# A change to a kernel

A Trainium2 kernel in Tile. Each change is traced through the code before it is run; then its result is given, and at the end why.

## The inputs

From the reference program:

~~~python
D_MODEL = 1024
BATCH = 1
SEQ = 256
DEPTH = 2
GRID_W = 64
CTX_LEN = 256
N_EVEN = (DEPTH + 1) // 2
N_ODD = DEPTH // 2
EPS = 1e-6
POOL_WINDOWS = (2, 4, 8, 16)
POOL_GROUPS = len(POOL_WINDOWS)
POOL_GROUP_DIM = D_MODEL // 16
POOL_DIM = POOL_GROUPS * POOL_GROUP_DIM
HEAD_DIM = 128
N_Q_HEADS = 6
N_KV_HEADS = 2
Q_PER_KV = N_Q_HEADS // N_KV_HEADS
ATTN_DIM = N_Q_HEADS * HEAD_DIM
KV_DIM = N_KV_HEADS * HEAD_DIM
ROPE_THETA = 10000.0
Q_BLOCK = 128
MIX_WIDTH = POOL_DIM + ATTN_DIM
IN_A_WIDTH = POOL_DIM + ATTN_DIM + 2 * KV_DIM
D_INNER = 2 * D_MODEL
SSM_HEAD_DIM = 64
SSM_HEADS = D_INNER // SSM_HEAD_DIM
SSM_GROUPS = 4
HEADS_PER_GROUP = SSM_HEADS // SSM_GROUPS
D_STATE = 128
D_CONV = 4
SSD_CHUNK = 128
CONV_DIM = D_INNER + 2 * SSM_GROUPS * D_STATE
IN_C_WIDTH = D_INNER + CONV_DIM + 2 * SSM_HEADS
D_FF = 2816
FFN_CONV = 3
kernel_name = "hybrid_pool_attn_ssd_convffn_dit"
~~~

The reference program's inputs, by name, type and shape:

~~~text
x: float32 [1, 256, 1024]
c: float32 [1, 1024]
ctx: float32 [1, 256, 1024]
c_ctx: float32 [1024]
ada_w: float32 [2, 1024, 6144]
ada_b: float32 [2, 6144]
norm_w: float32 [2, 4, 1024]
attn_w_in: float32 [1, 1024, 1536]
pool_w: float32 [1, 4, 64, 64]
pool_scale: float32 [1, 256]
q_gain: float32 [1, 128]
k_gain: float32 [1, 128]
attn_w_out: float32 [1, 1024, 1024]
ssm_w_in: float32 [1, 1024, 5184]
ssm_conv_w: float32 [1, 3072, 4]
ssm_conv_b: float32 [1, 3072]
ssm_A_log: float32 [1, 2, 32]
ssm_dt_bias: float32 [1, 2, 32]
ssm_D: float32 [1, 32]
ssm_norm_w: float32 [1, 2048]
ssm_w_out: float32 [1, 2048, 1024]
ffn_w_up: float32 [2, 1024, 5632]
ffn_conv_w: float32 [2, 5632, 3]
ffn_conv_b: float32 [2, 5632]
ffn_w_down: float32 [2, 2816, 1024]
~~~

## The kernel

This version passes the check below. Parts that the changes do not touch are left out, as marked.

~~~python
from contextlib import ExitStack
import numpy as np
import concourse.bass as bass
import concourse.tile as tile
from concourse import mybir
from concourse._compat import with_exitstack
F32 = mybir.dt.float32
F32R = mybir.dt.float32r
AF = mybir.ActivationFunctionType
ALU = mybir.AluOpType
AX = mybir.AxisListType
PSUM = bass.MemoryType.PSUM
DRAM = bass.MemoryType.DRAM
P = 128
D = 1024
KD = 8
SEQ = 256
EPS = 1e-6
HD = 128
FF = 2816
KF = 22
LAT = (0, 1)
CTX = (2, 3)
class Lay:
    def __init__(self):
        self.at = {}
        self.n = 0
    def add(self, name, cols):
        self.at[name] = (self.n, cols)
        self.n += cols
def _layout(items):
    lay = Lay()
    for n, c in items:
        lay.add(n, c)
    return lay
L_ID = _layout([("ident", 128), ("cond", 16), ("nw00", 8), ("nw02", 8), ("nw10", 8), ("nw12", 8)])
L_AT = _layout([("cos", 256), ("sin", 256), ("qg", 128), ("qgs", 128), ("kg", 128), ("kgs", 128),
                ("psc", 2), ("poolw", 256)])
L_FF = _layout([("cw0", 132), ("cb0", 44), ("cw1", 132), ("cb1", 44)])
L_SS = _layout([("tri", 640), ("cw", 96), ("cb", 24), ("D", 16), ("nw", 16), ("dtb", 64), ("alog", 64)])
def host_arrays(inp):
# ... lines 42 to 44 left out
    def fm(v):
        return v.reshape(-1, P).T
    def bc(v):
        return np.broadcast_to(v.reshape(1, -1), (P, v.size))
    def up(w):
        n = w.shape[1] // P
        return np.ascontiguousarray(w.reshape(KD, P, n, P).transpose(2, 1, 0, 3).reshape(n, P, D))
    def mv(w):
        nk, nh = w.shape[0] // P, w.shape[1] // 512
        return np.ascontiguousarray(w.reshape(nk // 2, 2, P, nh, 512).transpose(3, 0, 2, 1, 4).reshape(nh, nk // 2, P, D))
# ... lines 55 to 95 left out
    rows = SEQ // 64
    row = np.repeat(np.arange(rows, dtype=f), 64)
    col = np.tile(np.arange(64, dtype=f), rows)
# ... lines 99 to 106 left out
    for gi, wd in enumerate((2, 4, 8, 16)):
# ... lines 108 to 113 left out
    for gi in range(4):
# ... lines 115 to 124 left out
def tile_backbone(ctx: ExitStack, tc: tile.TileContext, ins, out, dbg=None):
    nc = tc.nc
    V, A, G, T = nc.vector, nc.scalar, nc.gpsimd, nc.tensor
    def in_order(*engines):
        return tc.manual_schedule(engines={e.engine for e in engines})
    keep = tc.keep_in_program_order
    dbg = dbg or {}
    cp = ctx.enter_context(tc.tile_pool(name="cp", bufs=1))
    wp = ctx.enter_context(tc.tile_pool(name="wp", bufs=4))
    hp = ctx.enter_context(tc.tile_pool(name="hp", bufs=1))
    rp = ctx.enter_context(tc.tile_pool(name="rp", bufs=5))
    tp = ctx.enter_context(tc.tile_pool(name="tp", bufs=14))
    sp = ctx.enter_context(tc.tile_pool(name="sp", bufs=4))
    pp = ctx.enter_context(tc.tile_pool(name="pp", bufs=5, space=PSUM))
    pa = ctx.enter_context(tc.tile_pool(name="pa", bufs=2, space=PSUM))
    dp = ctx.enter_context(tc.tile_pool(name="dp", bufs=2, space=DRAM))
    def bank():
        return pp.tile([P, 512], F32, tag="b", name="bank")
    def bank_c():
        return pa.tile([P, 512], F32, tag="c", bufs=1, name="bankc")
    def bank_a():
        return pa.tile([P, 512], F32, tag="a", bufs=2, name="banka")
    class Filler:
        def __init__(self):
            self.q = []
        def add(self, gen):
            self.q.append(gen)
        def step(self, us):
            while us > 0 and self.q:
                try:
                    us -= next(self.q[0])
                except StopIteration:
                    self.q.pop(0)
        def drain(self):
            self.step(1e9)
    fl = Filler()
    def big(shape, dt, name):
        return rp.tile(shape, dt, tag="r16", name=name)
    def tmp(shape, dt=F32, name="tmp"):
        return tp.tile(shape, dt, tag="t2", name=name)
    def tmq(shape, dt=F32):
        return tp.tile(shape, dt, tag="t1", bufs=6, name="tmq")
    pid = cp.tile([P, L_ID.n], F32, tag="pid", name="pid")
    nc.sync.dma_start(out=pid, in_=ins["pid"])
    def pidv(n):
        o, c = L_ID.at[n]
        return pid[:, o:o + c]
    ident = pidv("ident")
    X = []
    for t in range(4):
        X.append(cp.tile([P, D], F32, tag=f"x{t}", name=f"x{t}"))
    def load_x(t):
        nc.sync.dma_start(out=X[t], in_=ins["x" if t < 2 else "ctx"][(t % 2) * P:(t % 2 + 1) * P, :])
    load_x(0)
    load_x(1)
    mh = cp.tile([P, 8], F32, tag="mh", name="mh")
    G.memset(mh, -0.5)
    pff = cp.tile([P, L_FF.n], F32, tag="pff", name="pff")
    def ffv(n):
        o, c = L_FF.at[n]
        return pff[:, o:o + c]
    def wload(src):
        raw = wp.tile([P, D], F32, tag="wr", bufs=4, name="wr")
        nc.sync.dma_start(out=raw, in_=src)
        return raw
    def ada_raw():
        return wp.tile([P, D], F32, tag="wr", bufs=4, name="ar")
    def wsplit(src, dst=None, pin=False):
        raw = wload(src)
        hi = dst[0] if dst else wp.tile([P, D], F32R, tag="wh", bufs=4, name="wh")
        a = A.activation(out=hi, in_=raw, func=AF.Copy)
        if pin:
            keep(a)
        lo = dst[1] if dst else wp.tile([P, D], F32R, tag="wl", bufs=4, name="wl")
        V.tensor_tensor(out=lo, in0=raw, in1=hi.bitcast(F32), op=ALU.subtract)
        return hi, lo
    def mm3(ps, a, b, start, stop, pin=False):
        m = T.matmul(ps, a[0], b[0], start=start, stop=False)
        if pin:
            keep(m)
        T.matmul(ps, a[0], b[1], start=False, stop=False)
        T.matmul(ps, a[1], b[0], start=False, stop=stop)
    sc = cp.tile([P, KD, 2, 16], F32, tag="sc", name="sc")
    c2 = sp.tile([P, 2, KD], F32, tag="c2", bufs=1, name="c2")
    A.activation(out=c2, in_=pidv("cond").rearrange("p (s k) -> p s k", s=2), func=AF.Silu)
    V.tensor_copy(sc, c2.rearrange("p s k -> p k s").unsqueeze(3).to_broadcast([P, KD, 2, 16]))
    def ada_mm(ps, k, raws, o, n, last):
        for j in range(4):
            T.matmul(ps[32 * j:32 * j + 32, o:o + n], sc[:, k].rearrange("p a b -> p (a b)"), raws[j],
                     start=(k == 0), stop=last, skip_group_check=True, tile_position=(0, 32 * j))
    def ada_first(l):
        ps = bank_c()
        for half in range(2):
            more = big([P, 4, D], F32, "adaw")
            for k in range(KD):
                raw = more[:, k // 2] if k % 2 else ada_raw()
                src = ins["ada_w"][k * P:(k + 1) * P, 0:2 * D].rearrange("p (c f) -> p c f", c=2)
                nc.sync.dma_start(out=raw.rearrange("p (c f) -> p c f", c=2), in_=src[:, :, half * 512:half * 512 + 512])
                ada_mm(ps, k, [raw[:, j * 256:(j + 1) * 256] for j in range(4)], half * 256, 256, k == KD - 1)
                if k == KD - 2:
                    bt = tmp([P, 256])
                    nc.sync.dma_start(out=bt, in_=ins["ada_b"][0, :, half * 256:half * 256 + 256])
                yield 0.5
            sb = tmp([P, 256])
# ... lines 229 to 232 left out
            for s in range(2):
                if half == 0:
                    mod_tile(f"S{l}a{s}")
                    mod_tile(f"G{l}a{s}")
                col = lambda c0: pt[:, 0:2, c0:c0 + 33:32].rearrange("p q u -> p u q")
                kk = lambda t: t[:, 4 * half:4 * half + 4].rearrange("p (u q) -> p u q", u=2)
                V.tensor_copy(kk(mods[f"S{l}a{s}"]), col(16 * s))
                V.scalar_tensor_tensor(out=kk(mods[f"G{l}a{s}"]), in0=col(64 + 16 * s), scalar=1.0, in1=kk(pidv(f"nw{l}0")),
                                       op0=ALU.add, op1=ALU.mult)
            yield 0.0
    def ada_sum(u, w):
        ps = bank_c()
        for k in range(0, KD, 2048 // (4 * w)):
            raws = [ada_raw() for _ in range(2)]
            for h in range(2):
                if w == 512:
                    src = ins["ada_w"][k * P:(k + 1) * P, u * 2048 + h * D:u * 2048 + (h + 1) * D]
                else:
                    src = ins["ada_w"][(k + h) * P:(k + h + 1) * P, u * 2048:u * 2048 + D]
                nc.sync.dma_start(out=raws[h], in_=src)
            if w == 512:
                ada_mm(ps, k, [raws[j // 2][:, (j % 2) * 512:(j % 2) * 512 + 512] for j in range(4)], 0, 512, k == KD - 1)
            else:
                for h in range(2):
                    ada_mm(ps, k + h, [raws[h][:, j * 256:j * 256 + 256] for j in range(4)], 0, 256, k + h == KD - 1)
            if k + 2048 // (4 * w) == KD:
                bt = tmp([P, w])
                nc.sync.dma_start(out=bt, in_=ins["ada_b"][u, :, 0:w])
            yield 0.95
        sb = tmp([P, w])
        V.tensor_tensor(out=sb, in0=ps[:, :w], in1=bt, op=ALU.add)
        yield 0.1
        pt = bank_c().rearrange("p (q c) -> p q c", q=4)
        for q in range(w // P):
            T.transpose(pt[:, q, :], sb[:, q * P:(q + 1) * P], ident)
        return sb, pt
    class Dots:
        ORDER = [(0, 0), (0, 1), (0, 2), (0, 3), (1, 0), (1, 1), (1, 2), (0, 4), (0, 5), (0, 6)]
        def __init__(self, pool):
            self.pool, self.gen, self.owed = pool, self.run(), -1.0
            self.cbs = {s: self.cond(s, hp.tile([P, D], F32, tag=f"gw{s}", bufs=1, name="gw")) for s in range(2)}
            self.pda = cp.tile([P, 80], F32, tag="pda", name="pda")
            nc.sync.dma_start(out=self.pda, in_=ins["pda"])
            self.gc = cp.tile([P, P], F32, tag="gc", name="gc")
            G.memset(self.gc, 0.0)
            self.late = []
        def cond(self, s, cb):
            keep(G.dma_start(out=cb, in_=ins["cc"][s].partition_broadcast(P)))
            return cb
        def wt(self):
            return self.pool.tile([P, D], F32, tag="wt", bufs=3, name="wt")
        def run(self):
            for s, p in self.ORDER:
                if p in (0, 4):
                    cb = self.cond(s, self.wt()) if p else self.cbs.pop(s)
                    keep(A.activation(out=cb, in_=cb, func=AF.Silu))
                shift = {1: f"S1a{s}", 4: "S1f0"}.get(p)
                dst = mod_tile(shift) if shift else sp.tile([P, 8], F32, tag="dots", bufs=4, name="dots")
                for k in range(KD):
                    wt = self.wt()
                    keep(G.dma_start(out=wt, in_=ins["ada_wt"][p * KD + k]))
                    keep(V.tensor_tensor_reduce(out=wt, in0=wt, in1=cb, scale=1.0, scalar=self.pda[:, p * KD + k:p * KD + k + 1],
                                                op0=ALU.mult, op1=ALU.add, accum_out=dst[:, k:k + 1]))
                    if k == 3:
                        self.turn()
                    yield
                if p in (2, 5):
                    n, w = (f"G1a{s}", "nw10") if p == 2 else ("G1f0", "nw12")
                    V.scalar_tensor_tensor(out=mod_tile(n), in0=dst, scalar=1.0, in1=pidv(w), op0=ALU.add, op1=ALU.mult)
                elif not shift:
                    i, o, n = {0: (s, 56, f"0f{s}"), 3: (2, 64, "1a0"), 6: (3, 72, "1f0")}[p]
                    V.tensor_tensor(out=self.gc[:, 32 * i:32 * i + 8], in0=dst, in1=self.pda[:, o:o + 8], op=ALU.mult)
                    self.late.append((i, n))
        def turn(self):
            if not self.late:
                return
            pt = bank_c()[:, :P]
            T.transpose(pt, self.gc, ident)
            for i, n in self.late:
                r = slice(32 * i, 32 * i + 8)
                row = tmq([P, P])
                A.activation(out=row[r], in_=pt[r], func=AF.Copy)
                dt = dp.tile([8, P], F32, tag=f"gd{n}", bufs=1, name="gd")
                G.dma_start(out=dt, in_=row[r])
                gws[n] = dt
            self.late = []
        def step(self, n):
            self.owed += n
            while self.owed >= 1.0:
                self.owed -= 1.0
                next(self.gen, None)
        def drain(self):
            for _ in self.gen:
                pass
            self.turn()
    dots = []
    mods = {}
    def mod_tile(n):
        t = cp.tile([P, 8], F32, tag="m" + n, name="m" + n)
        mods[n] = t
        return t
    gws = {}
    def gate_rows(sb, streams, n):
        nr = tmp([P, 512])
        nc.sync.dma_start(out=nr[0:64], in_=ins["nrow0"])
        gt = tmp([P, 512])
        r = slice(0, 64)
        V.tensor_tensor(out=gt[r], in0=sb[r], in1=nr[r], op=ALU.mult)
        for s in streams:
            dt = dp.tile([2, 512], F32, tag=f"gd{n}{s}", bufs=1, name="gd")
            for j in range(2):
                p0 = 32 * j + 16 * s
                G.dma_start(out=dt[j:j + 1, :], in_=gt[p0:p0 + 1, :])
            gws[f"{n}{s}"] = dt
    def gate_load(n, s, slot):
        w = hp.tile([P, D], F32, tag=f"gw{slot}", bufs=1, name="gw")
        G.dma_start(out=w, in_=gws[f"{n}{s}"].rearrange("a b -> (a b)").partition_broadcast(P))
        gws[f"{n}{s}"] = w
    def unit(u):
# ... lines 352 to 355 left out
        for s in range(2):
            if u == 1:
                c0 = 64 + 16 * s
                V.tensor_copy(mod_tile(f"S0f{s}").rearrange("p (j q) -> p j q", j=2),
                              pt[:, :, c0:c0 + 33:32].rearrange("p q j -> p j q"))
            else:
                V.scalar_tensor_tensor(out=mod_tile(f"G0f{s}").rearrange("p (j q) -> p j q", j=4),
# ... lines 363 to 366 left out
    def rsqrt(ss):
        n = ss.shape[1]
        r = sp.tile([P, n], F32, tag="rs", bufs=8, name="rs")
        G.tensor_tensor(out=r, in0=ss, in1=mh[:, :n], op=ALU.pow)
        return r
    BF16 = mybir.dt.bfloat16
    side = []
    def aside(n=1):
        for _ in range(n):
            if side:
                next(side[0], None)
    def normed(x):
        s2 = sp.tile([P, 2], F32, tag="ss2", bufs=8, name="ss2")
        xn = [tmp([P, 512]) for _ in range(2)]
        A.activation(out=xn[0], in_=x[:, 0:512], func=AF.Square, scale=1.0 / 32.0, accum_out=s2[:, 0:1])
        V.tensor_tensor_reduce(out=xn[1], in0=x[:, 512:1024], in1=x[:, 512:1024], scale=1.0 / D, scalar=EPS, op0=ALU.mult,
                               op1=ALU.add, accum_out=s2[:, 1:2])
        ss = sp.tile([P, 1], F32, tag="ss", bufs=8, name="ss")
        V.tensor_tensor(out=ss, in0=s2[:, 0:1], in1=s2[:, 1:2], op=ALU.add)
# ... lines 386 to 390 left out
    def make_h(tiles, h, gain, shift, base, stage=None, fill=(0.0, 0.0), stops=(), full=None):
        n = len(tiles) * P
        q = 512 // n
        xn = [normed(X[t]) for t in tiles]
        fl.step(fill[0])
        pss = [bank().rearrange("p (k t) -> p k t", k=q) for _ in range(KD // q)]
        for i, x in enumerate(xn):
            for k in range(KD):
                T.transpose(pss[k // q][:, k % q, i * P:(i + 1) * P], x[k // 4][:, (k % 4) * P:(k % 4 + 1) * P], ident)
            if i == 0:
                fl.step(fill[1])
        src = [pss[k // q][:, k % q] for k in range(KD)]
        if stage is not None:
            for kk in range(4):
                A.activation(out=stage[:, 2 * kk:2 * kk + 2, base:base + 256], in_=pss[kk], func=AF.Copy)
            src = [stage[:, k, base:base + 256] for k in range(KD)]
        yield
        for k in range(KD):
            if k in stops:
                yield
            g, sh = mods[gain][:, k:k + 1], mods[shift][:, k:k + 1]
            hi, lo = (a[:, k, base:base + n] for a in h)
            ht = full[k // 4][:, k % 4] if full else tmq([P, n])
            if k % 2 == 0:
                A.activation(out=hi, in_=src[k], func=AF.Identity, scale=g, bias=sh)
                V.tensor_scalar(out=ht, in0=src[k], scalar1=g, scalar2=sh, op0=ALU.mult, op1=ALU.add)
            else:
                A.activation(out=ht, in_=src[k], func=AF.Identity, scale=g, bias=sh)
                A.activation(out=hi, in_=ht, func=AF.Copy)
            V.tensor_tensor(out=lo, in0=ht, in1=hi.bitcast(F32), op=ALU.subtract)
    def run(*gens):
        for gen in gens:
            for _ in gen:
                pass
    def act_tiles(n):
        return big([P, KD, 512], F32R, n + "h"), big([P, KD, 512], F32R, n + "l")
    class Resid:
        def __init__(self, t, gate, pre=None):
            self.t, self.pre, self.gate = t, pre, gate
            self.gw = gws[gate + ("0" if t < 2 else "1")]
            self.s2 = sp.tile([P, 2], F32, tag="rss2", bufs=8, name="rss2")
            self.ys = {}
        def half(self, i, ps):
            y = tmp([P, 512])
            last = len(self.ys) == 1
            A.activation(out=tmq([P, 512], BF16) if last else y, in_=ps, func=AF.Square,
                         scale=self.pre[1] if self.pre else 1.0 / 32.0, accum_out=self.s2[:, i:i + 1])
            gw = self.gw[:, i * 512:(i + 1) * 512]
            if self.pre:
                V.scalar_tensor_tensor(out=y, in0=ps, scalar=self.pre[0], in1=gw, op0=ALU.mult, op1=ALU.mult)
            else:
                V.tensor_tensor(out=y, in0=ps, in1=gw, op=ALU.mult)
            self.ys[i] = y
            if not last:
                return
            ss = sp.tile([P, 1], F32, tag="ss", bufs=8, name="ss")
            V.tensor_scalar(out=ss, in0=self.s2[:, 0:1], scalar1=self.s2[:, 1:2], scalar2=EPS, op0=ALU.add, op1=ALU.add)
            r = rsqrt(ss)
            aside()
            x = X[self.t]
            for j, yy in sorted(self.ys.items()):
                xj = x[:, j * 512:(j + 1) * 512]
                V.scalar_tensor_tensor(out=xj, in0=yy, scalar=r, in1=xj, op0=ALU.mult, op1=ALU.add)
            if self.gate in dbg:
                nc.sync.dma_start(out=dbg[self.gate][self.t * P:(self.t + 1) * P, :], in_=x)
    def down(name, act, nk, groups, gate, pre=None, lead=2, room=None, tick=None, end=None, pre_acts=0):
        src = ins[name]
        tiles = [t for g in groups for t in g]
        res = {}
        nkp = nk // 2
        class Acts:
            def __init__(self, g):
                self.c0, self.n, self.a = g[0] * P, len(g) * P, {}
            def __call__(self, k):
                q = 4 if self.n == P else 1
                k0 = k - k % q
                if k0 not in self.a:
                    self.a[k0] = act(k0, min(q, nk - k0), self.c0, self.n)
                return [a[:, k - k0] for a in self.a[k0]]
        def prod(pss, w, k, g, ak, pin=False):
            wk = [a[:, (k % 2) * 512:(k % 2) * 512 + 512] for a in w]
            for i, t in enumerate(g):
                mm3(pss[t], [a[:, i * P:(i + 1) * P] for a in ak], wk, k == 0, k == nk - 1, pin)
        ws = {}
        def ahead(i):
            if i not in ws and i < 2 * nkp:
                ws[i] = wsplit(src[i // nkp, i % nkp], spare.pop(0) if i >= nkp + 4 and spare else None, pin=i >= nkp)
        both = Acts(tiles)
        spare = []
        def first():
            pss = {t: (bank_a if len(tiles) == 2 or t in CTX else bank)() for t in tiles}
            acts = both
            for kp in range(nkp):
                ahead(kp)
                for k in (2 * kp, 2 * kp + 1):
                    ak = acts(k)
                    if k % 2 == 0:
                        ahead(kp + 1)
                    prod(pss, ws[kp], k, tiles, ak)
                    yield 0.65 * len(tiles)
                del ws[kp]
            first.pss = pss
        def second():
            def halves():
                for t in tiles:
                    res[t] = Resid(t, gate, pre(t) if pre else None)
                    res[t].half(0, first.pss[t])
            pss = {t: bank() for t in groups[0]}
            if room:
                spare.extend(room())
            acts = [Acts(g) for g in groups]
            def part(gi, kp):
                g = groups[gi]
                for k in (2 * kp, 2 * kp + 1):
                    prod(pss, ws[nkp + kp], k, g, acts[gi](k), tick is not None)
                    yield 0.65 * len(g)
            def rest():
                for kp in range(nkp - lead, nkp):
                    yield from part(1, kp)
            ahead(nkp)
            for step in range(nkp):
                ahead(nkp + step + 1)
                if tick:
                    tick()
                if step == 1:
                    halves()
                    pss.update({t: bank() for t in groups[1]})
                run(part(0, step))
                if step >= lead:
                    run(part(1, step - lead))
            if end:
                end()
            for k in range(nk - 2 * lead, min(nk, nk - 2 * lead + pre_acts)):
                acts[1](k)
            for t in groups[0]:
                res[t].half(1, pss[t])
            fl.add(rest())
            yield groups[0]
            fl.drain()
            for t in groups[1]:
                res[t].half(1, pss[t])
            yield groups[1]
        first.split = lambda n: [both(k) for k in range(n)]
        return first, second
    def attention():
        with ExitStack() as es:
            ap_ = es.enter_context(tc.tile_pool(name="at", bufs=1))
            pat = ap_.tile([P, L_AT.n], F32, tag="pat", name="pat")
            def pv(n):
                o, c = L_AT.at[n]
                return pat[:, o:o + c]
            stage = big([P, KD, 512], F32, "stage")
            h = act_tiles("h0")
            ws0 = []
            u0 = unit(0)
            lat = make_h(LAT, h, "G0a0", "S0a0", 0, stage, stops=(4,))
            cx = make_h(CTX, h, "G0a1", "S0a1", 256, stage, stops=(4,))
            next(lat)
            for _ in range(3):
                next(u0)
            load_x(2)
            load_x(3)
            next(cx)
            for _ in range(6):
                next(u0)
            ws0 += [wsplit(ins["w_in"][0, kp]) for kp in range(2)]
            next(lat)
            next(cx)
            run(u0)
            ws0 += [wsplit(ins["w_in"][0, kp]) for kp in range(2, 4)]
            run(lat)
            nc.sync.dma_start(out=pat, in_=ins["pat"])
            nc.sync.dma_start(out=pff, in_=ins["pff"])
            run(cx)
            rope = {}
            for n in ("k", "q"):
                rc = ap_.tile([P, 2, P], F32, tag=n + "rc", name=n + "rc")
                rs = ap_.tile([P, 2, P], F32, tag=n + "rs", name=n + "rs")
# ... lines 569 to 572 left out
                rope[n] = (rc, rs)
            kq = [big([P, 8, 512], F32R, f"kq{i}") for i in range(2)]
            kT = [a[:, 0:2] for a in kq]
            qT = [a[:, 2:8] for a in kq]
            vs = ap_.tile([P, 4, 256], F32, tag="vs", name="vs")
            def heads(ps, t, nh, kind, dst, h0):
# ... lines 579 to 581 left out
                ss = sp.tile([P, 4], F32, tag="ss4", bufs=4, name="ss4")
# ... lines 583 to 601 left out
                else:
                    V.tensor_tensor(out=ro[:, :nh], in0=qn[:, :nh],
                                    in1=pv(kind + "g").unsqueeze(1).to_broadcast([P, nh, P]), op=ALU.mult)
                def turn():
                    pt = bank().rearrange("p (h t) -> p h t", h=4)
                    for i in range(nh):
                        T.transpose(pt[:, i], ro[:, i], ident)
                    o = slice(t * P, (t + 1) * P)
                    A.activation(out=dst[0][:, h0:h0 + nh, o], in_=pt[:, :nh], func=AF.Copy)
                    V.tensor_tensor(out=dst[1][:, h0:h0 + nh, o], in0=pt[:, :nh],
                                    in1=dst[0][:, h0:h0 + nh, o].bitcast(F32), op=ALU.subtract)
                return turn
            def chunk(c):
                ws = ws0 if c == 0 else wnext + [wsplit(ins["w_in"][1, kp]) for kp in range(1, 4)]
                return lambda k, a, b: [w[:, (k % 2) * 512 + a:(k % 2) * 512 + b] for w in ws[k // 2]]
            def col(a, t):
                return [x[:, t * P:(t + 1) * P] for x in a]
            turn = None
            wnext = []
            ada1, ada2 = unit(1), unit(2)
            def ada_step(a):
                next(a, None)
            for c in range(2):
                wk = chunk(c)
                pss = [(bank_a, bank)[t % 2]() for t in range(4)] if c == 0 else []
                for t, ps in enumerate(pss):
                    for k in range(4):
                        mm3(ps, [a[:, k, t * P:(t + 1) * P] for a in h], wk(k, 0, 512), k == 0, False)
# ... lines 630 to 644 left out
            padded, pooled = [], []
            def last_chunk(turn):
                ws2 = [wsplit(ins["w_in"][2, kp]) for kp in range(4)]
                wk = lambda k, a, b: [w[:, (k % 2) * 512 + a:(k % 2) * 512 + b] for w in ws2[k // 2]]
# ... lines 649 to 691 left out
            def pool_out(m):
                ps = bank()
                T.matmul(ps, pv("poolw").rearrange("p (m o) -> p m o", m=2)[:, m], pooled[m].rearrange("p s t -> p (s t)"),
                         start=True, stop=True)
                o, _ = L_AT.at["psc"]
                pf = tmp([P, 512])
                V.tensor_scalar(out=pf, in0=ps, scalar1=pat[:, o + m:o + m + 1], scalar2=None, op0=ALU.mult)
                hi, lo = mixes[m][:, 0, 3], mixes[m][:, 1, 3]
                A.activation(out=hi, in_=pf, func=AF.Copy)
                V.tensor_tensor(out=lo, in0=pf, in1=hi.bitcast(F32), op=ALU.subtract)
            scale = HD ** -0.5
            class Att:
                def __init__(self, t, g):
                    self.t, self.g = t, g
                    self.keys = slice(0, 512) if t < 2 else slice(256, 512)
                    self.nkt = 4 if t < 2 else 2
                def scores(self):
                    t, g, nk = self.t, self.g, self.nkt * P
                    self.pe = []
                    for i in range(3):
# ... lines 712 to 714 left out
                        mx = sp.tile([P, 1], F32, tag="mx", bufs=8, name="mx")
# ... lines 716 to 718 left out
                        sm = sp.tile([P, 1], F32, tag="sm", bufs=8, name="sm")
# ... lines 720 to 722 left out
                        self.pe.append(e)
                def turn(self):
                    self.pts = []
                    for kt in range(self.nkt):
                        pt = bank()
                        for i in range(3):
                            T.transpose(pt[:, i * P:(i + 1) * P], self.pe[i][:, kt * P:(kt + 1) * P], ident)
                        sb = tmp([P, 384])
                        if kt % 2 == 0:
                            V.tensor_copy(sb, pt[:, :384])
                        else:
                            A.activation(out=sb, in_=pt[:, :384], func=AF.Copy)
                        self.pts.append(sb)
                def values(self):
                    t, g = self.t, self.g
                    kt0 = 0 if t < 2 else 2
                    po = bank()
                    for kt in range(self.nkt):
                        T.matmul(po[:, :384], vs[:, kt0 + kt, g * P:(g + 1) * P], self.pts[kt], start=(kt == 0),
                                 stop=(kt == self.nkt - 1))
                    pov = po[:, :384].rearrange("p (h t) -> p h t", h=3)
                    d0, d1 = (mixes[g][:, i, 0:3, t * P:(t + 1) * P] for i in range(2))
                    A.activation(out=d0, in_=pov, func=AF.Copy)
                    V.tensor_tensor(out=d1, in0=pov, in1=d0.bitcast(F32), op=ALU.subtract)
            order = [(2, 0, 0), (3, 0, 1), (4, 0, 2), (5, 1, 0), (6, 1, 1), (7, 1, 2), (0, 0, 3), (1, 1, 3)]
            res = {}
            def out_split(half):
                return [wsplit(ins["w_out"][half, kp]) for kp in range(4)]
            def out_prod(half, ws, t, bk):
                ps = bk()
                for n, (k, m, i) in enumerate(order):
                    mm3(ps, [mixes[m][:, j, i, t * P:(t + 1) * P] for j in range(2)],
                        [w[:, (k % 2) * 512:(k % 2) * 512 + 512] for w in ws[k // 2]], n == 0, n == 7)
                    yield 0.65
                if t not in res:
                    res[t] = Resid(t, "0a")
                res[t].half(half, ps)
# ... lines 760 to 788 left out
            for i in range(2, 8):
# ... lines 790 to 795 left out
                ada_step(ada2)
                fl.step(1.8)
                atts[i].turn()
                fl.step(1.8)
                atts[i].values()
                if i == 2:
                    pool_out(0)
                    pool_out(1)
                if i in (2, 3):
                    fl.add(out_prod(0, ws, i - 2, bank_a))
                if i == 5:
                    ws1 = out_split(1)
# ... lines 808 to 812 left out
            fl.add(out_prod(1, ws1, 3, bank_a))
            fl.step(1.0)
            ws = out_split(0)
            fl.add(out_prod(0, ws, 2, bank_a))
            fl.add(out_prod(0, ws, 3, bank_a))
            yield LAT
            fl.drain()
            yield CTX
    def dump_fm(n, a):
        for i in range(2):
            for k in range(KD):
                nc.sync.dma_start(out=dbg[n][i, k * P:(k + 1) * P, :], in_=a[i][:, k, :].bitcast(F32))
    def dump_x(n, tiles):
        if n in dbg:
            for t in tiles:
                nc.sync.dma_start(out=dbg[n][t * P:(t + 1) * P, :], in_=X[t])
    raws1 = []
    def ffn(l, prev, nt):
        N = nt * P
        ns = nt // 2
        h = None
        cw = ffv(f"cw{l}").rearrange("p (m j) -> p m j", j=3)
        cb = ffv(f"cb{l}")
        def prod(ps, w, o, n):
            for k in range(KD):
                mm3(ps[:, o:o + n], [a[:, k * P:(k + 1) * P] for a in w], [a[:, k, o:o + n] for a in h], k == 0, k == KD - 1)
                yield 0.65 * n / 512
        early = [0, KF, 1, KF + 1]
        ews, eps, hs = [], [], []
        def lat_first():
            for m, bk in zip(early, (bank_a, bank_a, bank, bank)):
                ews.append(wsplit(ins[f"w_up{l}"][m]))
                eps.append(bk())
                yield from prod(eps[-1], ews[-1], 0, 256)
        full, rows = [], {}
        def counted(t, gen):
            rows[t] = 0
            for _ in gen:
                rows[t] += 1
                yield
        def tile_first(t):
            if t == 0:
                eps.extend([bank_a(), bank_a(), bank_c(), bank()])
            for k in range(KD):
                yield 0.9
                while rows[t] < k + 2 and next(hs[t], True) is None:
                    pass
                for w, ps in zip(range(4), eps):
                    T.matmul(ps[:, t * P:(t + 1) * P], raws1[0][:, w, k * P:(k + 1) * P], full[t][k // 4][:, k % 4],
                             start=(k == 0), stop=(k == KD - 1), skip_group_check=True)
        for g in prev:
            if h is None and nt == 4:
                h = act_tiles("f")
            elif h is None:
                b = big([P, 2, KD, 256], F32R, "f")
                h = b[:, 0], b[:, 1]
            if g == LAT:
# ... lines 870 to 874 left out
            else:
# ... lines 876 to 878 left out
                hs.append(counted(g[0], make_h(g, h, f"G{l}f0", f"S{l}f0", g[0] * P, fill=(6.9 if g == (0,) else 100.0, 0.0),
                                               stops=range(1, KD), full=full[-1])))
                next(hs[-1])
                if g == (0,):
                    side.append(hs[0])
                    aside(2)
                else:
                    side.clear()
                    run(tile_first(1), hs[1])
        per = 4096 // N
        gts = [big([P, per, N], F32, f"g{i}") for i in range((KF + per - 1) // per)]
        gT = lambda m: gts[m // per][:, m % per]
        def conv(ps, m):
            u = tmp([P, 512])
            A.activation(out=u[:, :N], in_=ps[:, :N], func=AF.Identity, scale=cw[:, m, 1:2], bias=cb[:, m:m + 1])
            u3 = u[:, :N].rearrange("p (s t) -> p s t", s=ns)
            p3 = ps[:, :N].rearrange("p (s t) -> p s t", s=ns)
            V.scalar_tensor_tensor(out=u3[:, :, 1:256], in0=p3[:, :, 0:255], scalar=cw[:, m, 0:1],
                                   in1=u3[:, :, 1:256], op0=ALU.mult, op1=ALU.add)
            V.scalar_tensor_tensor(out=u3[:, :, 0:255], in0=p3[:, :, 1:256], scalar=cw[:, m, 2:3],
                                   in1=u3[:, :, 0:255], op0=ALU.mult, op1=ALU.add)
            return u
        def glu(m, val, gate):
            A.activation(out=gate[:, :N], in_=gate[:, :N], func=AF.Silu)
            V.tensor_tensor(out=gT(m), in0=val[:, :N], in1=gate[:, :N], op=ALU.mult)
        us = []
        for i, (m, ps) in enumerate(zip(early, eps)):
            if ns == 2:
                run(prod(ps, ews[i], 256, 256))
            us.append(conv(ps, m))
        glu(0, us[0], us[1])
        glu(1, us[2], us[3])
        first = 2
        if ns == 2:
            es = ExitStack()
            dots.append(Dots(es.enter_context(tc.tile_pool(name="ar", bufs=3))))
        def gsplit(k, m, c0, n):
            g = gts[k // per][:, k % per:k % per + m, c0:c0 + n]
            mk = tmp if m * n > 256 else tmq
            hi, lo = tmp([P, m, n], F32R), mk([P, m, n], F32R)
            A.activation(out=hi, in_=g, func=AF.Copy)
            V.tensor_tensor(out=lo, in0=g, in1=hi.bitcast(F32), op=ALU.subtract)
            return hi, lo
        def room():
            xw = [big([P, 4, D], F32R, "xw") for _ in range(2)]
            return [(xw[i // 2][:, 2 * (i % 2)], xw[i // 2][:, 2 * (i % 2) + 1]) for i in range(4)]
        def end():
            dots[0].drain()
            es.close()
        down_first, down_second = down(f"w_dn{l}", gsplit, KF, [LAT, CTX] if ns == 2 else [(0,), (1,)], f"{l}f",
                                       **(dict(tick=lambda: dots[0].step(0.8), end=end, lead=5, room=room, pre_acts=4) if ns == 2 else {}))
        for m in range(first, KF):
            us = []
            if m == KF - 1:
                down_first.split(2 + l)
            for mm in (m, m + KF):
                w = wsplit(ins[f"w_up{l}"][mm])
                ps = bank()
                run(prod(ps, w, 0, N))
                us.append(conv(ps, mm))
                if ns == 2:
                    dots[0].step(1.43)
            glu(m, *us)
        fl.drain()
        if ns == 2:
            gate_load("0f", 0, 0)
            gate_load("0f", 1, 1)
        for _ in down_first():
            if ns == 2:
                dots[0].step(0.7)
                if not dots[0].gen.gi_frame:
                    dots[0].turn()
        yield from down_second()
    def ssm(prev):
        with ExitStack() as es:
            g = next(prev)
            ap_ = es.enter_context(tc.tile_pool(name="ss", bufs=1))
            pss = ap_.tile([P, L_SS.n], F32, tag="pss", name="pss")
            nc.sync.dma_start(out=pss, in_=ins["pss"])
            def pv(n):
                o, c = L_SS.at[n]
                return pss[:, o:o + c]
            tri = pv("tri").rearrange("p (i c) -> p i c", i=5)
            le, ge, gt_, lt, ones = (tri[:, i] for i in range(5))
            cw = pv("cw").rearrange("p (m j) -> p m j", j=4)
            cb_ = pv("cb")
            hh = act_tiles("h1")
            def proj(ps, m, N, w=None, nxt=None):
                w = w or wsplit(ins["w_sin"][m])
                for k in range(KD):
                    if nxt and k in nxt:
                        nxt[k]()
                    mm3(ps[:, :N], [a[:, k * P:(k + 1) * P] for a in w], [a[:, k, :N] for a in hh], k == 0, k == KD - 1)
                    yield 0.65 * N / 512
            def conv(*a):
                for f in conv_steps(*a):
                    f()
            def conv_steps(ps, ch, ns, u, cw=cw, cb_=cb_):
                N = 256 * ns
                A.activation(out=u, in_=ps[:, :N], func=AF.Identity, scale=cw[:, ch, 2:3], bias=cb_[:, ch:ch + 1])
                u3 = u.rearrange("p (s t) -> p s t", s=ns)
                p3 = ps[:, :N].rearrange("p (s t) -> p s t", s=ns)
                def tap(j, sh):
                    if sh > 0:
                        a, b = u3[:, :, sh:256], p3[:, :, 0:256 - sh]
                    else:
                        a, b = u3[:, :, 0:256 + sh], p3[:, :, -sh:256]
                    V.scalar_tensor_tensor(out=a, in0=b, scalar=cw[:, ch, j:j + 1], in1=a, op0=ALU.mult, op1=ALU.add)
                def last():
                    if cw is not cwh:
                        A.activation(out=u, in_=u, func=AF.Silu)
                        return
                    th = tmp([P, 512])
                    A.activation(out=th[:, :N], in_=u, func=AF.Tanh)
                    A.activation(out=th[:, :N], in_=th[:, :N], func=AF.Copy, bias=1.0)
                    G.tensor_tensor(out=u, in0=u, in1=th[:, :N], op=ALU.mult)
                return [lambda: tap(1, 1), lambda: tap(0, 2), lambda: tap(3, -1), last]
            cwh = ap_.tile([P, 120], F32, tag="cwh", name="cwh")
            o, _ = L_SS.at["cw"]
            G.tensor_scalar(out=cwh, in0=pss[:, o:o + 120], scalar1=0.5, scalar2=None, op0=ALU.mult)
            cwh, cbh = cwh[:, 0:96].rearrange("p (m j) -> p m j", j=4), cwh[:, 96:120]
            bct = []
            state = {}
            zearly = {}
            def z_tile(j, t2=False, w=None, nxt=None):
                zp = (bank_a if t2 and j != 1 else bank)()
                yield from proj(zp, 10 + 2 * j, 256, w, nxt)
                zs = (tmp if t2 else tmq)([P, 256])
                A.activation(out=zs, in_=zp[:, :256], func=AF.Tanh, scale=0.5)
                V.scalar_tensor_tensor(out=zs, in0=zs, scalar=1.0, in1=zp[:, :256], op0=ALU.add, op1=ALU.mult)
                zearly[j] = zs
            def c_first():
                for j in range(3):
                    yield from z_tile(j, True, wsplit(ins["w_sin"][10 + 2 * j]))
                for g in range(4):
                    ps = (bank_a, bank)[g % 2]()
                    yield from proj(ps, 5 + g, 256, wsplit(ins["w_sin"][5 + g]))
                    conv(ps, 20 + g, 1, bct[1][:, g])
            run(make_h(LAT, hh, "G1a0", "S1a0", 0, fill=(6.0, 1.0)))
            for g in prev:
                if g == CTX:
                    b = big([P, 4096], F32, "bct")
                    bct += [b[:, 0:2048].rearrange("p (g t) -> p g t", g=4), b[:, 2048:3072].rearrange("p (g t) -> p g t", g=4),
                            b[:, 3072:4096].rearrange("p (g t n) -> p g t n", g=4, t=2)]
# ... lines 1023 to 1026 left out
            def projd(m, N):
                ps = (bank, bank_a)[m % 2]()
                run(proj(ps, m, N))
                return ps
            ps = projd(0, 512)
            dts = tmp([P, 512])
            A.activation(out=dts, in_=ps, func=AF.Copy)
            pt = bank().rearrange("p (t c) -> p t c", t=4)
            for t in range(4):
                T.transpose(pt[:, t], dts[:, t * P:(t + 1) * P], ident)
            def t64(name):
                return ap_.tile([P, 4, 64], F32, tag=name, name=name)
# ... lines 1039 to 1072 left out
            ex = ap_.tile([P, 448], F32, tag="ex", name="ex")
            A.activation(out=ex, in_=cs[:, :448], func=AF.Exp)
            EX = ex[:, 0:128].rearrange("p (i h) -> p i h", h=32)
            WS = ex[:, 128:384].rearrange("p (d t h) -> p t d h", d=2, t=4)
            ET = ex[:, 384:448].rearrange("p (d h) -> p d h", d=2)
            VX = ap_.tile([P, 2, 64], F32, tag="VX", name="VX").rearrange("p t (d h) -> p t d h", d=2)
            dt4 = dt.rearrange("p t (d h) -> p t d h", d=2)
            V.tensor_tensor(out=VX, in0=dt4[:, 2:4], in1=WS[:, 2:4], op=ALU.mult)
            XC = ap_.tile([P, 2, 32], F32, tag="XC", name="XC")
# ... lines 1082 to 1085 left out
            LW = ap_.tile([72, 4, P], F32R, tag="LW", name="LW")
# ... lines 1087 to 1094 left out
            for d in range(2):
                for c in range(2):
# ... lines 1097 to 1099 left out
                    mm(cl[:, i], ld[:, c, d].rearrange("p r h -> p (r h)"), ident, False, i == 3)
            def head_rows(hi, lo, src, scale):
                nh = tmp([64, 4, P], F32R)
                A.activation(out=hi, in_=src[0:32], func=AF.Copy, scale=scale)
                A.activation(out=nh[32:64], in_=src[32:64], func=AF.Copy, scale=scale)
                V.scalar_tensor_tensor(out=lo, in0=src[32:64], scalar=scale, in1=nh[32:64].bitcast(F32), op0=ALU.mult,
                                       op1=ALU.subtract)
# ... lines 1107 to 1113 left out
            def b_conv(g):
                conv(projd(1 + g, 512), 16 + g, 2, BT[:, g])
            def b_turn(g):
                pt = bank()
                for t in range(2):
                    T.transpose(pt[:, t * P:(t + 1) * P], BT[:, g, 256 + t * P:256 + (t + 1) * P], ident)
                A.activation(out=Bk[:, g], in_=pt[:, :256].rearrange("p (t n) -> p t n", t=2), func=AF.Copy)
# ... lines 1121 to 1123 left out
            acc = ap_.tile([P, 256], F32, tag="acc", name="acc")
            G.memset(acc, 0.0)
            def gsplit(k, m, c0, n):
                g = gt[:, k:k + m, c0:c0 + n]
                mk = tmp if m * n > 256 else tmq
                hi, lo = tmp([P, m, n], F32R), mk([P, m, n], F32R)
                A.activation(out=hi, in_=g, func=AF.Copy)
                V.tensor_tensor(out=lo, in0=g, in1=hi.bitcast(F32), op=ALU.subtract)
                return hi, lo
            wsp = {}
            def ahead(m):
                return lambda: wsp.__setitem__(m, wsplit(ins["w_sin"][m]))
# ... lines 1136 to 1149 left out
            def stream():
                for j in range(1, 16):
                    yield from inputs(j)
            cbs = {}
            def group_products(g):
                pc = bank().rearrange("p (c l) -> p c l", c=2)
                for c in range(2):
                    T.matmul(pc[:, c], BT[:, g, c * P:(c + 1) * P], CT[:, g], start=True, stop=True)
                CB = tmp([P, 2, 256])
                A.activation(out=CB, in_=pc, func=AF.Copy)
                CM = [tmp([P, 2, 2, P]) for _ in range(2)]
                for c in range(2):
                    G.tensor_tensor(out=CM[c], in0=CB[:, c, c * P:(c + 1) * P].unsqueeze(1).unsqueeze(1).to_broadcast([P, 2, 2, P]),
                                    in1=tri[:, 0:2].unsqueeze(2).to_broadcast([P, 2, 2, P]), op=ALU.mult)
                cbs[g] = CB, CM
            decays = {}
            def decay_exp(j):
                for c in range(2):
                    pm = bank().rearrange("p (d h l) -> p d h l", d=2, h=2)
                    for d in range(2):
                        T.matmul(pm[:, d], LW[:, 2 * d + c], hr[:, 2 * j:2 * j + 2], start=(d == 0), stop=(d == 1),
                                 skip_group_check=True)
                    M = tmp([P, 2, 2, P])
                    V.tensor_scalar(out=M, in0=pm, scalar1=88.0, scalar2=None, op0=ALU.min)
                    A.activation(out=M, in_=M, func=AF.Exp)
                    decays[j, c] = M
            def decay_sum(j):
                Ms = []
                CM = cbs[j // 4][1]
                for c in range(2):
                    M = decays.pop((j, c))
                    V.tensor_tensor(out=M, in0=M, in1=CM[c], op=ALU.mult)
                    G.tensor_tensor(out=M[:, 0], in0=M[:, 0], in1=M[:, 1], op=ALU.add)
                    Ms.append(M[:, 0])
                decays[j] = Ms
# ... lines 1185 to 1207 left out
            gate_load("1f", 0, 1)
            def room():
                aw = big([P, 4, D], F32, "uw")
                for i, m in enumerate((0, KF, 1, KF + 1)):
                    nc.sync.dma_start(out=aw[:, i], in_=ins["w_up1"][m])
                raws1.append(aw)
                xw = [big([P, 4, D], F32R, "xw") for _ in range(2)]
                return [(xw[i // 2][:, 2 * (i % 2)], xw[i // 2][:, 2 * (i % 2) + 1]) for i in range(4)]
# ... lines 1216 to 1218 left out
            for j in range(16):
# ... lines 1220 to 1222 left out
                CB = cbs[g][0]
# ... lines 1224 to 1226 left out
                XD = tmp([P, 2, 2, 2, 64])
# ... lines 1228 to 1230 left out
                XL = tmq([P, 2, 2, 64])
                A.activation(out=XL, in_=pt[:, 0:2], func=AF.Copy)
                XW = tmq([P, 2, 2, 64])
# ... lines 1234 to 1288 left out
            ss = sp.tile([P, 2], F32, tag="ss2", bufs=8, name="ss2")
# ... lines 1290 to 1292 left out
            r32 = sp.tile([P, 2], F32, tag="rs", bufs=8, name="rs")
# ... lines 1294 to 1298 left out
    for _ in ffn(1, ssm(f0), 2):
# ... lines 1300 to 1304 left out
def kernel(**inputs):
    import concourse.bacc as bacc
    from concourse.bass_utils import run_bass_kernel_spmd
    arrays = host_arrays(inputs)
    nc = bacc.Bacc("TRN2", target_bir_lowering=False, num_devices=1)
    aps = {n: nc.dram_tensor("in_" + n, a.shape, mybir.dt.from_np(a.dtype), kind="ExternalInput").ap()
           for n, a in arrays.items()}
    o = nc.dram_tensor("out", (SEQ, D), F32, kind="ExternalOutput").ap()
    with tile.TileContext(nc) as tc:
        tile_backbone(tc, aps, o)
    r = run_bass_kernel_spmd(nc, [{"in_" + n: a for n, a in arrays.items()}], core_ids=[0])
    return r.results[0]["out"].reshape(1, SEQ, D)
~~~

## The check

Each version is built for the chip and then run in the instruction-level simulator with its race detector on. The run must end, and the outputs must be finite and agree with the reference within bounds. A version can fail by a data race, a semaphore race, a deadlock, NaN or inf, wrong values, a read of memory that it has not written, or a refusal by the build. The simulator fills memory that was never written with NaN and refuses most reads of bytes that still belong to an earlier tile. Tile gives a tile its slot at its first write; tiles of one tag take their slots in the order in which the code first writes them, while other ready work may be reordered; a deadlock over slots is found when the kernel is built.

## Change 1, to the kernel above

~~~diff
--- before.py
+++ after.py
@@ -277,7 +277,7 @@
             G.memset(self.gc, 0.0)
             self.late = []
         def cond(self, s, cb):
-            keep(G.dma_start(out=cb, in_=ins["cc"][s].partition_broadcast(P)))
+            keep(nc.sync.dma_start(out=cb, in_=ins["cc"][s].partition_broadcast(P)))
             return cb
         def wt(self):
             return self.pool.tile([P, D], F32, tag="wt", bufs=3, name="wt")
@@ -290,7 +290,7 @@
                 dst = mod_tile(shift) if shift else sp.tile([P, 8], F32, tag="dots", bufs=4, name="dots")
                 for k in range(KD):
                     wt = self.wt()
-                    keep(G.dma_start(out=wt, in_=ins["ada_wt"][p * KD + k]))
+                    keep(nc.sync.dma_start(out=wt, in_=ins["ada_wt"][p * KD + k]))
                     keep(V.tensor_tensor_reduce(out=wt, in0=wt, in1=cb, scale=1.0, scalar=self.pda[:, p * KD + k:p * KD + k + 1],
                                                 op0=ALU.mult, op1=ALU.add, accum_out=dst[:, k:k + 1]))
                     if k == 3:
@@ -453,19 +453,19 @@
                 V.scalar_tensor_tensor(out=xj, in0=yy, scalar=r, in1=xj, op0=ALU.mult, op1=ALU.add)
             if self.gate in dbg:
                 nc.sync.dma_start(out=dbg[self.gate][self.t * P:(self.t + 1) * P, :], in_=x)
-    def down(name, act, nk, groups, gate, pre=None, lead=2, room=None, tick=None, end=None, pre_acts=0):
+    def down(name, act, nk, groups, gate, pre=None, lead=2, room=None, tick=None, end=None, pre_acts=0, ring=None):
         src = ins[name]
         tiles = [t for g in groups for t in g]
         res = {}
         nkp = nk // 2
         class Acts:
             def __init__(self, g):
-                self.c0, self.n, self.a = g[0] * P, len(g) * P, {}
+                self.c0, self.n, self.a, self.make = g[0] * P, len(g) * P, {}, act
             def __call__(self, k):
                 q = 4 if self.n == P else 1
                 k0 = k - k % q
                 if k0 not in self.a:
-                    self.a[k0] = act(k0, min(q, nk - k0), self.c0, self.n)
+                    self.a[k0] = self.make(k0, min(q, nk - k0), self.c0, self.n)
                 return [a[:, k - k0] for a in self.a[k0]]
         def prod(pss, w, k, g, ak, pin=False):
             wk = [a[:, (k % 2) * 512:(k % 2) * 512 + 512] for a in w]
@@ -499,10 +499,29 @@
             if room:
                 spare.extend(room())
             acts = [Acts(g) for g in groups]
+            if ring:
+                space = ring()
+                turn = iter([space[i % len(space)] for i in range(2 * nk)])
+                for a in acts:
+                    a.make = lambda k0, m, c0, n: act(k0, m, c0, n, next(turn))
+            def nxt(gi, k):
+                order = rows
+                i = order.index((gi, k)) + 2
+                if i < len(order) and not (order[i][0] == 1 and order[i][1] >= nk - 2 * lead + pre_acts):
+                    acts[order[i][0]](order[i][1])
+            rows = []
+            for step in range(nkp):
+                rows += [(0, 2 * step), (0, 2 * step + 1)]
+                if step >= lead:
+                    rows += [(1, 2 * (step - lead)), (1, 2 * (step - lead) + 1)]
+            rows += [(1, k) for k in range(nk - 2 * lead, nk)]
             def part(gi, kp):
                 g = groups[gi]
                 for k in (2 * kp, 2 * kp + 1):
-                    prod(pss, ws[nkp + kp], k, g, acts[gi](k), tick is not None)
+                    ak = acts[gi](k)
+                    if ring:
+                        nxt(gi, k)
+                    prod(pss, ws[nkp + kp], k, g, ak, tick is not None)
                     yield 0.65 * len(g)
             def rest():
                 for kp in range(nkp - lead, nkp):
@@ -912,21 +931,27 @@
         if ns == 2:
             es = ExitStack()
             dots.append(Dots(es.enter_context(tc.tile_pool(name="ar", bufs=3))))
-        def gsplit(k, m, c0, n):
+        def gsplit(k, m, c0, n, to=None):
             g = gts[k // per][:, k % per:k % per + m, c0:c0 + n]
             mk = tmp if m * n > 256 else tmq
-            hi, lo = tmp([P, m, n], F32R), mk([P, m, n], F32R)
-            A.activation(out=hi, in_=g, func=AF.Copy)
-            V.tensor_tensor(out=lo, in0=g, in1=hi.bitcast(F32), op=ALU.subtract)
+            hi, lo = to or (tmp([P, m, n], F32R), mk([P, m, n], F32R))
+            a = A.activation(out=hi, in_=g, func=AF.Copy)
+            v = V.tensor_tensor(out=lo, in0=g, in1=hi.bitcast(F32), op=ALU.subtract)
+            if to:
+                keep(a)
+                keep(v)
             return hi, lo
         def room():
-            xw = [big([P, 4, D], F32R, "xw") for _ in range(2)]
-            return [(xw[i // 2][:, 2 * (i % 2)], xw[i // 2][:, 2 * (i % 2) + 1]) for i in range(4)]
+            xw = [big([P, 4, D], F32R, "xw") for _ in range(1)]
+            return [(xw[i // 2][:, 2 * (i % 2)], xw[i // 2][:, 2 * (i % 2) + 1]) for i in range(2)]
+        def ring():
+            a = big([P, 8, 2, 1, 256], F32R, "ring")
+            return [(a[:, i, 0], a[:, i, 1]) for i in range(8)]
         def end():
             dots[0].drain()
             es.close()
         down_first, down_second = down(f"w_dn{l}", gsplit, KF, [LAT, CTX] if ns == 2 else [(0,), (1,)], f"{l}f",
-                                       **(dict(tick=lambda: dots[0].step(0.8), end=end, lead=5, room=room, pre_acts=4) if ns == 2 else {}))
+                                       **(dict(tick=lambda: dots[0].step(0.8), end=end, lead=4, room=room, pre_acts=4, ring=ring) if ns == 2 else {}))
         for m in range(first, KF):
             us = []
             if m == KF - 1:
~~~

### Trace

1. The diff, hunk by hunk.
 - `cond`: the broadcast load of `cb` moves from the GpSimd queue to `nc.sync` and is still wrapped in `keep`.
 - `run`: the load of `wt` (tag "wt", 3 slots) makes the same move.
 - `down` signature and `Acts`: `ring=None` is added, and the maker is called through `self.make`.
 - `second`: ring space, an iterator `turn`, a list `rows`, a look-ahead `nxt`, and `part` calling it before `prod`.
 - `gsplit`: an optional destination `to`, with `keep` on both writers when it is given.
 - `room`: one "r16" tile instead of two, two spare weight pairs instead of four.
 - `ring()`: one "r16" tile of `[P, 8, 2, 1, 256]` F32R.
 - The call: `lead=5` becomes `lead=4`, and `ring=ring` is passed, only for `ns == 2`.

2. Engine change of the `Dots` loads. Is a DMA from sync legal here? The source and destination are both float32 (`wt`, `cb`), with no cast and no accumulate. The Trainium skill, in its DMA page, reserves cast and accumulate for the GpSimd path. A partition-broadcast source repeats reads only, and that page allows a source to repeat. The operand is legal.

3. Can a kept sync load wait on something behind it? `wt` has 3 slots. Each is read by the kept `V.tensor_tensor_reduce` traced right after its load, and `cb` for p = 4 takes one of the three. For `p in (0, 4)` with p = 4, `cb` then lives through 24 products (p = 4, 5, 6), leaving two slots that turn over one at a time. For its slot of tag "wt", a load waits only for a reduction traced before it. This closes on `keep(V.tensor_tensor_reduce(out=wt, in0=wt, in1=cb, ...` standing directly after each load.

4. Ring shape. `big([P, 8, 2, 1, 256])` is 8·2·256·4 = 16384 bytes per partition, the same as `[P, 4, D]` at 4 bytes. `a[:, i, 0]` is `[P, 1, 256]`. With groups LAT and CTX, `self.n` = 256, so `q = 1` and m = 1, and `g` is `[P, 1, 256]`. The shapes agree, and `return [a[:, k - k0] for a in self.a[k0]]` indexes 0.

5. Space in tag "r16" (5 slots). In `ffn(0)` the two `act_tiles("f")` and three `gts` (`per` = 8, 22 tiles of work) fill five. Before the change `room` took two tiles when `h` was finished. Now `room` takes one and `ring` one. The sum is unchanged, and `h` is last read in `run(prod(ps, w, 0, N))`, traced before `second`.

6. Ring turnover. `turn` holds 2·22 = 44 entries, and the two `Acts` make 22 each. First trips: `acts[0](0)` takes entry 0, `nxt(0,0)` makes (0,2) in entry 1, `acts[0](1)` takes entry 2, `nxt(0,1)` makes (0,3) in entry 3. After that (0,2) is cached and `nxt` makes row 4. Middle trip, step 4: rows (0,8), (0,9), (1,0), (1,1), each made two rows ahead. End: at (1,12) and (1,13) the rows (1,14) and (1,15) are made. `pre_acts` then adds (1,16) and (1,17), while 18 to 21 are excluded by `order[i][1] >= nk - 2 * lead + pre_acts` (22 − 8 + 4 = 18) and made when used. At most about four entries are unread when a new one is written, against eight in the ring. Could an entry be overwritten before its read is traced? No: an entry comes back after 8 makes.

7. `rows` is assigned after `def nxt` but before any `part` runs, so the closure finds it. `rows` has 2·11 + 2·7 + 8 = 44 items, each unique, so `order.index` is well defined.

8. Weight slots. `ahead(i)` calls `wsplit(src[...], spare.pop(0) if i >= nkp + 4 and spare else None, pin=i >= nkp)`. Let j = i − 11. The second pass uses j = 0..10. Without a spare, hi and lo come from tags "wh" and "wl", with `bufs=4` each. The spares are two now, so j = 4 and j = 5 take them, and neither returns to `spare`. The "wh" users in order are j = 0, 1, 2, 3, 6, 7, 8, 9, 10. Is four enough with the new lead?

9. Last readers. Weight j is read by group 0 at step j and by group 1 at step j + 4, through `if step >= lead: run(part(1, step - lead))`. For j = 7..10 the group 1 read is in `rest()`. The writer of j is traced at the start of step j − 1 (`ahead(nkp + step + 1)`).
 - j = 6, traced at step 5: needs j = 0, whose last read is at step 4. Free.
 - j = 7, step 6: needs j = 1, read at step 5. Free.
 - j = 8, step 7: needs j = 2, read at step 6. Free.
 - j = 9, step 8: needs j = 3, read at step 7. Free.
 - j = 10, step 9: the four slots hold j = 6, 7, 8, 9. The earliest to end is j = 6, last read by `part(1, 6)` at step 10.

10. Can `part(1, 6)` run before j = 10 is loaded? Step 10 traces `run(part(0, step))` first, whose products read `ws[21]`, that is j = 10. `part(1, 6)` follows. `prod(pss, ws[nkp + kp], k, g, ak, tick is not None)` passes pin = True, since `tick` is given for `ns == 2`, and `mm3` does `keep(m)` on the first matmul of each product. So on TensorE the kept matmul of `part(0, 10)` stands before the kept matmul of `part(1, 6)`. The first needs hi of j = 10. Its writer needs a "wh" slot. The slot needs the readers of j = 6 to finish, and those include the kept matmuls of `part(1, 6)`. That is a cycle.

11. Does the same count hold before the change? With lead 5 and four spares, j = 4..7 used spares and "wh" held 0, 1, 2, 3, 8, 9, 10. j = 10 reused the slot of j = 2, read by group 1 at step 7, long before step 9. At step 10 the live weights were j = 5..10, three in spares and three in "wh". Now five are live at step 10 (j = 6..10), all in "wh" with four slots. The passing version had the room and this one lacks it by one.

12. Could another order escape? The `wsplit` copy is itself kept (`pin=i >= nkp`), and the later kept ring copies on ScalarE follow it, which only tightens the wait. `del ws[kp]` exists only in `first`, and slots end with the last traced access in any case. The spares at j = 4, 5 are parts of one tile and are not offered again. The call with `lead=2` and no `tick` is untouched: it holds at most three or four weights.

13. Weighing. The ring, the look-ahead and the queue change show no fault in the printed lines. The slot cycle at j = 10 in `down_second` of layer 0 does not depend on timing, because the pins fix the order of its matmuls. It lies over slots, so it should appear while the kernel is built, before any value is computed. The forecast is a deadlock.

Verdict before the run: it deadlocks (chance of passing: 4 in 100).

### Result

The version deadlocked.

~~~text
DeadlockException: Deadlock detected!
Tile gw_5854 (needed by I-5855, InstDMACopy from kernel.py::349) is waiting for a slot of tag 'gw0' of pool 'hp' (bufs=1); all of that tag's slots are held by gw_4105.
Tile wh_4907 (needed by I-4908, InstActivation from kernel.py::195) is waiting for a slot of tag 'wh' (without tag= or offset=, a tile's tag is its name) of pool 'wp' (bufs=4); all of that tag's slots are held by wh_4746, wh_4787, wh_4828, wh_4866.
Tile wr_5298 (needed by I-5299, InstDMACopy from kernel.py::188) is waiting for a slot of tag 'wr' (without tag= or offset=, a tile's tag is its name) of pool 'wp' (bufs=4); all of that tag's slots are held by wr_4905, wr_5195, wr_5229, wr_5263.
If the tiles on a line above must be live at the same time, raise bufs= for their tag or give some of them another tag.
  line 1338, in kernel: with tile.TileContext(nc) as tc:
~~~

## Why change 1 failed

Another version passed the same check. Against the failing version (the hunks that bear on the fault; 4 others are left out):

~~~diff
--- before.py
+++ after.py
@@ -474,7 +476,8 @@
         ws = {}
         def ahead(i):
             if i not in ws and i < 2 * nkp:
-                ws[i] = wsplit(src[i // nkp, i % nkp], spare.pop(0) if i >= nkp + 4 and spare else None, pin=i >= nkp)
+                q = (i - nkp) % (4 + len(spare)) - 4
+                ws[i] = wsplit(src[i // nkp, i % nkp], spare[q] if i >= nkp and q >= 0 else None, pin=i >= nkp)
         both = Acts(tiles)
         spare = []
         def first():
@@ -931,27 +915,21 @@
         if ns == 2:
             es = ExitStack()
             dots.append(Dots(es.enter_context(tc.tile_pool(name="ar", bufs=3))))
-        def gsplit(k, m, c0, n, to=None):
+        def gsplit(k, m, c0, n):
             g = gts[k // per][:, k % per:k % per + m, c0:c0 + n]
             mk = tmp if m * n > 256 else tmq
-            hi, lo = to or (tmp([P, m, n], F32R), mk([P, m, n], F32R))
-            a = A.activation(out=hi, in_=g, func=AF.Copy)
-            v = V.tensor_tensor(out=lo, in0=g, in1=hi.bitcast(F32), op=ALU.subtract)
-            if to:
-                keep(a)
-                keep(v)
+            hi, lo = tmp([P, m, n], F32R), mk([P, m, n], F32R)
+            A.activation(out=hi, in_=g, func=AF.Copy)
+            V.tensor_tensor(out=lo, in0=g, in1=hi.bitcast(F32), op=ALU.subtract)
             return hi, lo
         def room():
-            xw = [big([P, 4, D], F32R, "xw") for _ in range(1)]
-            return [(xw[i // 2][:, 2 * (i % 2)], xw[i // 2][:, 2 * (i % 2) + 1]) for i in range(2)]
-        def ring():
-            a = big([P, 8, 2, 1, 256], F32R, "ring")
-            return [(a[:, i, 0], a[:, i, 1]) for i in range(8)]
+            xw = [big([P, 4, D], F32R, "xw") for _ in range(2)]
+            return [(xw[i // 2][:, 2 * (i % 2)], xw[i // 2][:, 2 * (i % 2) + 1]) for i in range(4)]
         def end():
             dots[0].drain()
             es.close()
         down_first, down_second = down(f"w_dn{l}", gsplit, KF, [LAT, CTX] if ns == 2 else [(0,), (1,)], f"{l}f",
-                                       **(dict(tick=lambda: dots[0].step(0.8), end=end, lead=4, room=room, pre_acts=4, ring=ring) if ns == 2 else {}))
+                                       **(dict(tick=lambda: dots[0].step(0.8), end=end, lead=5, room=room, pre_acts=4) if ns == 2 else {}))
         for m in range(first, KF):
             us = []
             if m == KF - 1:
~~~

The fault is a slot cycle over tag "wh" (`bufs=4`) in layer 0's second half of `down`. `room` now gives two spare pairs, and `spare.pop(0) if i >= nkp + 4 and spare` spends them on weights j = 4 and 5 (j = i − 11). So j = 0 to 3 and 6 to 10 use "wh". With `lead=4`, group 1 reads weight j at step j + 4.

Weight 10, written by `ahead(nkp + step + 1)` at step 9, needs the slot of weight 6. That slot is freed only by `part(1, 6)` in step 10. The pinned matmuls of `part(0, 10)` stand before those of `part(1, 6)` and need weight 10. The kept ring copy for (1, 12) also follows the pinned split of weight 10 on ScalarE.

The message names wh_4907 waiting on four "wh" tiles, likely weights 6 to 9. Its source wr_4905 is still held, so the "wr" line likely follows from it, as does the gw0 line.

In the repair, `room` returns four pairs and `q = (i - nkp) % (4 + len(spare)) - 4` sends j = 4 to 7 to them. Weight 10 then takes the slot of weight 2, last read at step 7 with `lead=5`. This cures the cycle. The rule comes from the message and the stated rules of Tile slots.

On a chip. The build stops while the instructions are being ordered, so no program exists and nothing reaches a chip.

The trace in hindsight. The forecast was right. Step 10 decided it: weight 10 needs the slot of weight 6, whose readers are pinned behind the readers of weight 10. Recounted: nine "wh" users, five weights live at step 10 (6 to 10) against four slots, 44 rows in the look-ahead. The message's wh_4907 with four holders fits this count.

Step 2 took the dtype of the loads from left-out `host_arrays`, and step 12 judged the other `down` calls partly from unseen lines. The printed hunks do not show on which queue the passing version issues the `wt` and `cond` loads, so whether that move alone passes is not shown. The ring was taken out in the passing version, so its turnover in step 6 stays not run.

To carry over. When a change cuts spare buffers or alters the lag between two readers of one weight, list which weight takes which slot up to the last one, and check that its slot's last reader is not pinned behind a reader of the new weight.
